# A change to a kernel

A Trainium2 kernel in raw Bass. Each change is traced through the code before it is run; then its result is given, and at the end why.

## The inputs

From the reference program:

~~~python
D_MODEL = 1024
BATCH = 1
SEQ = 512
DEPTH = 1
GRID_W = 64
D_CONV = 512
CONV_K = 31
NA_HEADS = 8
NA_HEAD_DIM = 64
D_NA = NA_HEADS * NA_HEAD_DIM
D_IN = 2 * D_CONV + 3 * D_NA
D_MIX = D_CONV + D_NA
WIN_H = 8
WIN_W = 16
QB = WIN_W
KBW = 2 * WIN_W
N_COL_BLOCKS = GRID_W // QB
N_EXPERTS = 32
TOP_K = 4
D_FF = D_MODEL
SWIGLU_LIMIT = 7.0
SWIGLU_ALPHA = 1.702
MOE_BLOCK = 128
EPS = 1e-5
kernel_name = "hybrid_conformer_conv_natten2d_moe_encoder"
_drawn_inputs = setup_inputs
def setup_inputs(seed: int = 0) -> dict:
    key = jax.random.key(seed)
    ks = jax.random.split(key, 22)
    def nrm(k, shape, scale):
        return jax.random.normal(k, shape, jnp.float32) * scale
    return {
        "x": nrm(ks[0], (BATCH, SEQ, D_MODEL), 1.0),
        "g_mix": 1.0 + nrm(ks[1], (DEPTH, D_MODEL), 0.02),
        "w_in": nrm(ks[2], (DEPTH, D_MODEL, D_IN), D_MODEL ** -0.5),
        "b_in": nrm(ks[3], (DEPTH, D_IN), 0.01),
        "conv_w": nrm(ks[4], (DEPTH, CONV_K, D_CONV), CONV_K ** -0.5),
        "conv_b": nrm(ks[5], (DEPTH, D_CONV), 0.01),
        "ln_g": 1.0 + nrm(ks[6], (DEPTH, D_CONV), 0.02),
        "ln_b": nrm(ks[7], (DEPTH, D_CONV), 0.01),
        "rpb": nrm(ks[8], (DEPTH, NA_HEADS, 2 * WIN_H - 1, 2 * WIN_W - 1), 0.02),
        "w_out": nrm(ks[9], (DEPTH, D_MIX, D_MODEL), D_MIX ** -0.5),
        "b_out": nrm(ks[10], (DEPTH, D_MODEL), 0.01),
        "g_ffn": 1.0 + nrm(ks[11], (DEPTH, D_MODEL), 0.02),
        "w_router": nrm(ks[12], (DEPTH, D_MODEL, N_EXPERTS), D_MODEL ** -0.5),
        "b_router": nrm(ks[13], (DEPTH, N_EXPERTS), 0.01),
        "w_gate": nrm(ks[14], (DEPTH, N_EXPERTS, D_MODEL, D_FF), D_MODEL ** -0.5),
        "b_gate": nrm(ks[15], (DEPTH, N_EXPERTS, D_FF), 0.01),
        "w_up": nrm(ks[16], (DEPTH, N_EXPERTS, D_MODEL, D_FF), D_MODEL ** -0.5),
        "b_up": nrm(ks[17], (DEPTH, N_EXPERTS, D_FF), 0.01),
        "w_down": nrm(ks[18], (DEPTH, N_EXPERTS, D_FF, D_MODEL), D_FF ** -0.5),
        "b_down": nrm(ks[19], (DEPTH, N_EXPERTS, D_MODEL), 0.01),
        "g_final": 1.0 + nrm(ks[20], (D_MODEL,), 0.02),
    }
def setup_inputs(seed=0):
    import zlib
    import numpy as np
    out = dict(_drawn_inputs(seed))
    spreads = {}
    factors = {'ln_b': 4.794,
     'rpb': 4.608,
     'b_gate': 8.0,
     'b_up': 8.0,
     'b_down': 8.0,
     'g_final': 8.702,
     'b_in': 2.667}
    for name, (base, spread) in spreads.items():
        noise = np.random.default_rng([zlib.crc32(name.encode()), seed]).standard_normal(out[name].shape)
        drawn = base * np.exp(spread * noise) if base else spread * noise
        out[name] = __import__('jax').numpy.asarray(drawn.astype(out[name].dtype))
    for name, factor in factors.items():
        out[name] = (out[name] * factor).astype(out[name].dtype)
    return out
~~~

## The kernel

This version passes the check below. Parts that the changes do not touch are left out, as marked.

~~~python
import numpy as np
import concourse.bass as bass
from concourse import mybir
from contextlib import ExitStack
F32 = mybir.dt.float32
F32R = mybir.dt.float32r
BF16 = mybir.dt.bfloat16
I32 = mybir.dt.int32
U32 = mybir.dt.uint32
ALU = mybir.AluOpType
ACT = mybir.ActivationFunctionType
AX = mybir.AxisListType
P = 128
SEQ, D_MODEL = 512, 1024
GRID_W, N_ROWS = 64, 8
QB = 16
NQ = GRID_W // QB
D_CONV, CONV_K = 512, 31
PAD = CONV_K // 2
HEADS, HEAD_DIM = 8, 64
WIN_H, WIN_W = 8, 16
N_EXPERTS, TOP_K, D_FF = 32, 4, 1024
# ... lines 23 to 27 left out
HALF = D_MODEL // 2
# ... lines 29 to 31 left out
CAP = 128
SMALL = CAP // 2
NO_TOKEN = 2 * SEQ
EXTRA = (SEQ - 1) // CAP
MAX_OVERFLOW = (SEQ * TOP_K - 1) // CAP
N_BLOCKS = N_EXPERTS + MAX_OVERFLOW
LATE = N_EXPERTS - 2
COLS = N_BLOCKS + 2 - N_BLOCKS % 2
# ... lines 40 to 47 left out
SILU_TOP = float(SWIGLU_ALPHA * SWIGLU_LIMIT / (1.0 + np.exp(-SWIGLU_ALPHA * SWIGLU_LIMIT)))
TAIL = 8 + PIECES * (N_EXPERTS - 1)
EXTRA_BASE = PIECES * N_EXPERTS
def encoder_kernel(nc, x, g_mix, w_in, b_in, conv_w, conv_b, ln_g, ln_b, rpb, w_out, b_out,
# ... lines 52 to 54 left out
    with ctx:
        def sem(name):
            return ctx.enter_context(nc.semaphore(name))
        rpb_pad = nc.dram_tensor("rpb_pad", [QB, HEADS * RPB_H + 1, RPB_PITCH], F32, kind="Internal").ap()
        xn2_rows = nc.dram_tensor("xn2_rows", [SEQ, D_MODEL], F32, kind="Internal").ap()
        y_rows = nc.dram_tensor("y_rows", [N_BLOCKS * CAP, D_MODEL], F32, kind="Internal").ap()
        free = [-(-nc.sbuf_base // 64) * 64]
        def area(name, shape, dt=F32):
            at = free[0]
            size = int(np.prod(shape[1:])) * (2 if dt == BF16 else 4)
            free[0] = at + -(-size // 128) * 128 if name == "area_u" else at + -(-size // 32) * 32
            return nc.alloc_sbuf_tensor_at(name, shape, dt, offset=at), at
        def sb(name, shape, dt=F32):
            return area(name, shape, dt)[0]
        def over(name, at, word, shape, dt=F32R):
            return nc.alloc_sbuf_tensor_at(name, shape, dt, offset=at + 4 * word)
        h = sb("h", [P, NQ, D_MODEL])
        ring, ring_at = area("ring", [P, UNITS, KD * HALF])
        area_a, a_at = area("area_a", [P, 4096])
        area_q, q_at = area("area_q", [P, 2048])
        area_k, k_at = area("area_k", [P, 2048])
        area_v, v_at = area("area_v", [P, 2048])
        area_u, u_at = area("area_u", [P, CC * (SEQ + 2 * PAD)])
        area_m, m_at = area("area_m", [P, 4096])
        area_t, t_at = area("area_t", [P, HEADS * 384])
# ... lines 80 to 83 left out
        bias_gu = over("bias_gu", v_at, 1024, [P, D_MODEL])
# ... lines 85 to 91 left out
        xS = over("xS", k_at, 0, [P, KD, 2, SMALL])
        hS = over("hS", m_at, 2048, [P, KD, 2, SMALL])
        bias_u = over("bias_u", t_at, 1024, [P, D_MODEL])
        fold_d = over("fold_d", m_at, 1024, [SMALL, D_MODEL])
        gate_rows = over("gate_rows", q_at, 512, [P, NQ, P])
        gate_cols = over("gate_cols", v_at, 128, [P, NQ, P])
# ... lines 98 to 103 left out
        blk_1h = over("blk_1h", t_at, NJ * CAP, [P, NJ, COLS + 4])
        iota_i = over("iota_i", m_at, 1024, [P, 384], I32)
        iota_u = area_m[:, 1408:1792]
        before = area_m[:, 1792:1920]
# ... lines 108 to 112 left out
        q0_high = over("q0_high", v_at, 1024, [P, KD, P])
        q_high = over("q_high", ring_at, 1 * 4096, [P, 4, KD, P])
        k_high = over("k_high", ring_at, 2 * 4096, [P, 4, KD, P])
        v_high = over("v_high", ring_at, 3 * 4096, [P, KD, HALF])
        win_low = [over(f"win_low{i}", ring_at, i * 4096, [P, KD, HALF]) for i in range(1, 6)]
        wout_low = [over(f"wout_low{i}", ring_at, p * 4096, [P, KD, HALF]) for i, p in enumerate((6, 1))]
        wout_high = [over(f"wout_high{i}", ring_at, p * 4096, [P, KD, HALF]) for i, p in enumerate((2, 3))]
# ... lines 120 to 134 left out
        v_sb = area_v[:, :].rearrange("p (n f) -> p n f", n=NQ)
        u_pad = area_u[:, :].rearrange("p (c t) -> p c t", c=CC)
        mixedT = area_m[:, 0:2048].rearrange("p (k t) -> p k t", k=CC)
# ... lines 138 to 143 stand in the diff
        mask = area_m[:, 3072:3072 + 768]
        sq = area_u[:, 0:2048].rearrange("p (b t) -> p b t", b=CC)
        ln_rs = area_a[:, 1024:1536]
        convT_out = [area_u[:, 512 * c:512 * (c + 1)] for c in range(CC)]
        T_mid = area_t[:, 0:2048].rearrange("p (h t) -> p h t", h=HEADS)
        v_mix = area_t[:, 2048:3072].rearrange("p (n f) -> p n f", n=2)
# ... lines 150 to 152 left out
        PT_sb = area_a[:, 0:512].rearrange("p (b t) -> p b t", b=2)
        O_sb = area_a[:, 512:1024]
        wr = area_t[:, 2048:2304].rearrange("p (k e) -> p k e", k=KD)
        br_row = area_t[:, 2304:2336]
        xn2 = area_a[:, :].rearrange("p (n d) -> p n d", n=NQ)
        xn2T = [a[:, :].rearrange("p (b k t) -> p b k t", b=2, k=KD) for a in (area_q, area_k)]
        gffn_row = area_v[:, 0:1024]
        gfin_row = area_a[:, 0:1024]
        down_stage = area_a[:, 0:1024]
# ... lines 162 to 164 left out
        ROW_BUFS, ROW_SEMS = len(row_buf), 6
        y_sb = area_m[:, 1024:2048]
        bias_stage = area_m[:, 3072:4096]
        g_silu = area_t[0:CAP, 0:1024]
# ... lines 169 to 175 left out
        junk_norm = [area_t[:, 0:1024], area_t[:, 1024:2048]]
        junk = area_t[:, 0:1024]
        y_tok = ring[:, :, :].rearrange("p s f -> p (s f)").rearrange("p (i d) -> p i d", d=D_MODEL)
        out_tile = [w_raw[10 + n // 2][:, (n % 2) * D_MODEL:(n % 2 + 1) * D_MODEL] for n in range(NQ)]
        rpb_tile = area_t[0:HEADS * RPB_H + 1, 2048:2048 + RPB_PITCH]
        neg_max, row_sum = (area_m[:, 3584 + 32 * i:3616 + 32 * i] for i in range(2))
        late_at = NJ * (CAP + COLS + 4)
        top_val = area_t[:, late_at:late_at + 32].rearrange("p (n j) -> p n j", n=NQ)
        top_idx = over("top_idx", t_at, late_at + 32, [P, NQ, 8], U32)
        chosen = over("chosen", t_at, late_at + 64, [P, NQ, N_EXPERTS], BF16)
        tok_tab = over("tok_tab", t_at, late_at + 128, [CAP, COLS], I32)
        gates = area_t[:, late_at + 128 + COLS:late_at + 144 + COLS].rearrange("p (n j) -> p n j", n=NQ)
# ... lines 188 to 193 stand in the diff
        slot_f, gate_of_rank, gate_extra = (area_t[:, 2128 + NJ * i:2128 + NJ * (i + 1)] for i in (1, 2, 3))
        earlier = area_t[:, 2128 + 4 * NJ:2128 + 4 * NJ + 64].rearrange("p (n a b) -> p n a b", n=NQ, a=TOP_K)
        picked_rank = area_t[:, 2128 + 5 * NJ + 64:2128 + 5 * NJ + 128].rearrange("p (n a b) -> p n a b", n=NQ, a=TOP_K)
        rank_j = area_t[:, 2128 + 4 * NJ + 64:2128 + 5 * NJ + 64]
        place_j, rank, first_j, extra_j, is_extra, blk, pos, tmp_j = (area_v[:, NJ * i:NJ * (i + 1)] for i in range(8))
# ... lines 199 to 203 left out
        packed_i, upper_i = (over(name, k_at, 304 + NJ * i, [P, NJ], I32) for i, name in enumerate(("packed_i", "upper_i")))
        parts_i = over("parts_i", k_at, 336, [P, 3, NJ], I32)
        counts, n_extra, first_extra = (area_q[:, 128 + 32 * i:160 + 32 * i] for i in range(3))
        ovf_exp_f = area_v[0:1, 768:768 + MAX_OVERFLOW]
        cum = area_v[:, 640:640 + 4 * N_EXPERTS].rearrange("p (b e) -> p b e", b=2)
        ident = sb("ident", [P, P])
        mean_w, mean_at = area("mean_w", [P, P])
        sel_in = over("sel_in", mean_at, 0, [P, CAP])
        shift_sel = over("shift_sel", v_at, 896, [P, P])
        is_expert = sb("is_expert", [P, N_EXPERTS])
        ones_b = sb("ones_b", [P, P], BF16)
        before_b = sb("before_b", [P, P], BF16)
        colT, col_at = area("colT", [P, 32])
        order = over("order", col_at, 0, [P, N_EXPERTS], I32)
        convT = sb("convT", [P, P])
        logits = convT[:, :].rearrange("p (n e) -> p n e", n=NQ)
        small = sb("small", [P, 24])
        bq = small[:, 0:4]
        p_int = sb("p_int", [P, 3], I32)
        c_flt = sb("c_flt", [P, 3])
        win_lo, win_hi = small[:, 12:15], small[:, 15:18]
        iota_f = sb("iota_f", [P, 128])
        thresholds, tok_id = small[:, 8:8 + EXTRA], small[:, 4:8]
        row_gate, row_tok = small[:, 0:2], small[:, 2:4]
        row_tile = small[:, 12:20].rearrange("p (b n) -> p b n", b=2)
        minus_half, eps_col, one_col = (small[:, 20 + i:21 + i] for i in range(3))
        ss = sb("ss", [P, 3 * NQ])
        ms = sb("ms", [P, 3 * NQ])
# ... lines 232 to 237 stand in the diff
        x_loaded = [sem(f"x_loaded{n}") for n in range(NQ)]
        win_loaded = [sem(f"win_loaded{i}") for i in range(5)]
        wout_loaded = [sem(f"wout_loaded{i}") for i in range(2)]
# ... lines 241 to 250 left out
        iotas_ready = sem("iotas_ready")
# ... lines 252 to 256 left out
        rstd_ready = sem("rstd_ready")
# ... lines 258 to 267 left out
        proj_done = sem("proj_done")
# ... lines 269 to 299 left out
        xn2_ready = sem("xn2_ready")
# ... lines 301 to 316 left out
        zeros_ready = sem("zeros_ready")
        overflow_ready = sem("overflow_ready")
        xg_loaded = sem("xg_loaded")
# ... lines 320 to 328 left out
        late_rows_known = sem("late_rows_known")
# ... lines 330 to 339 left out
        halves_zeroed = sem("halves_zeroed")
# ... lines 341 to 349 left out
        h_tok_ready = sem("h_tok_ready")
        h_transposed = sem("h_transposed")
        hT_high_ready = sem("hT_high_ready")
# ... lines 353 to 358 stand in the diff
        extra_back = [sem(f"extra_back{n}") for n in range(NQ)]
        extra_added = sem("extra_added")
        combined = sem("combined")
# ... lines 362 to 364 left out
        def row_bcast(ap, n, offset=0):
            return bass.AP(ap.tensor, ap.offset + offset, [[0, P], [1, n]])
# ... lines 367 to 399 left out
        def _(sp):
            for n in range(NQ):
                sp.dma_start(h[:, n, :], x_blocks[n]).then_inc(x_loaded[n], 16)
            sp.dma_start(stage[0:20, 0, :], b_in[0].rearrange("(c p) -> c p", p=P)).then_inc(stage_loaded, 16)
            sp.dma_start(stage[0:CONV_K * CC, 1, :],
                         conv_w[0].rearrange("k (c p) -> (k c) p", p=P)).then_inc(stage_loaded, 16)
            for n in range(NQ):
                sp.wait_ge(x_loaded[n], 16)
            for i, col in enumerate((1, 0, 2, 3, 4)):
                sp.dma_start(unit(1 + i), win_v[:, :, col * HALF:(col + 1) * HALF]).then_inc(win_loaded[i], 16)
            spare = y_rows[LATE * CAP:, :].rearrange("(p i) (j f) -> p (i j) f", p=CAP, f=HALF)
            sp.wait_ge(rpb_stored, 16 * QB)
            copy_size = (HEADS * RPB_H + 1) * RPB_PITCH
            for pair in range(HEADS // 2):
                if pair:
                    sp.wait_ge(tables_ready, 8 * pair)
                for r in range(N_ROWS):
                    start = (2 * pair * RPB_H + WIN_H - 1 - r) * RPB_PITCH + QB - 1
                    src = bass.AP(rpb_pad.tensor, rpb_pad.offset + start,
                                  [[copy_size - 1, QB], [RPB_H * RPB_PITCH, 2], [1, RUN]])
# ... lines 420 to 428 stand in the diff
            sp.dma_start(unit(1), wout_v[:, :, HALF:]).then_inc(wout_loaded[1], 16)
            sp.wait_ge(proj_done, 20)
# ... lines 431 to 436 stand in the diff
            sp.wait_ge(xn2_stored, 16 * NQ)
            sp.wait_ge(xn2_transposed, 2 * NQ)
            sp.wait_ge(xg_loaded, 16)
            for i in (7, 8, 9, 11):
                load(i, 0)
            def reload(i, e, at):
                sp.wait_ge(piece_used, at + 1)
                load(i, e)
            def expert_at(b):
                return sp.value_load(order[0:1, bass.ds(b, 1)], min_val=0, max_val=N_EXPERTS - 1)
            sp.wait_ge(order_ready, 1)
            second = expert_at(1)
            for i in range(GATE, DOWN):
                if i == UP:
                    sp.wait_ge(gate_rows_ready, 1)
                    load(10, 0)
                reload(i, second, i)
            with sp.Fori(0, N_EXPERTS - 2) as j:
# ... lines 455 to 461 left out
            for c in range(4):
                sp.wait_ge(piece_used, PIECES * (N_EXPERTS - 2) + 8 + UP + c + 1)
                sp.dma_start(w_raw[UP + c][:, :], piece_src(DOWN + c, final)).then_inc(raw_piece[UP + c], 16)
            trips = sp.value_load(n_ovf[0:1, 0:1], min_val=0, max_val=MAX_OVERFLOW)
            with sp.If(trips > 0):
                sp.wait_ge(late_added, NQ)
                with sp.Fori(0, trips) as t:
                    e = sp.value_load(ovf_exp[0:1, bass.ds(t, 1)], min_val=0, max_val=N_EXPERTS - 1)
                    for i in range(PIECES):
                        reload(i, e, EXTRA_BASE - PIECES + PIECES * t + i)
            for n in range(NQ):
                sp.wait_ge(final_ready, n + 1)
                sp.dma_start(out_blocks[n], out_tile[n]).then_inc(out_stored, 16)
            sp.wait_ge(out_stored, 16 * NQ)
        @block.gpsimd
        def _(pool):
# ... lines 478 to 486 left out
            g.affine_select(out=ident[:, :], in_=ident[:, :], compare_op=ALU.not_equal, fill=1.0,
                            base=0, pattern=[[-1, P]], channel_multiplier=1).then_inc(consts_ready, 1)
            g.affine_select(out=before, in_=before, compare_op=ALU.is_gt, fill=0.0,
                            base=0, pattern=[[1, P]], channel_multiplier=-1).then_inc(consts_ready, 1)
            g.memset(zeros, 0.0).then_inc(zeros_ready, 1)
            g.memset(rpb_tile[:, :], 0.0).then_inc(rpb_zeroed, 1)
            g.iota(iota_i[:, :], [[QB, 3], [1, QB], [0, N_ROWS]], base=0, channel_multiplier=0).then_inc(iotas_ready, 1)
            pool.wait_ge(consts_ready, 8)
            g.tensor_copy(before_b[:, :], before).then_inc(consts_ready, 1)
            g.iota(p_int[:, 0:1], [[0, 1]], base=0, channel_multiplier=1).then_inc(iotas_ready, 1)
            g.iota(iota_f[:, :], [[1, 128]], base=0, channel_multiplier=0,
                   allow_small_or_imprecise_dtypes=True).then_inc(iotas_ready, 1)
            g.iota(tok_id[:, :], [[P, NQ]], base=-NO_TOKEN, channel_multiplier=1,
                   allow_small_or_imprecise_dtypes=True).then_inc(iotas_ready, 1)
            g.iota(thresholds[:, :], [[CAP, EXTRA]], base=CAP, channel_multiplier=0,
                   allow_small_or_imprecise_dtypes=True).then_inc(iotas_ready, 1)
# ... lines 503 to 509 left out
                g.tensor_tensor(rstd[:, i:i + 1], ms[:, i:i + 1], minus_half[:, :], ALU.pow).then_inc(rstd_ready, 1)
            for n in range(NQ):
                pool.wait_ge(ss_ready, n + 1)
                rstd_of(n, ss_ready)
# ... lines 514 to 523 stand in the diff
            def gather(b, first_row=0):
                if not (isinstance(b, int) and b == 0):
                    g.tensor_copy(tok_now[:, :], tok_tab[:, bass.ds(b, 1)])
                    pool.drain()
                g.indirect_dma_start(out=xg[first_row:CAP, :], out_offset=None, in_=xn2_rows,
                                     in_offset=bass.IndirectOffsetOnAxis(ap=tok_now[0:CAP - first_row, 0:1], axis=0),
                                     bounds_check=SEQ - 1, oob_is_err=False).then_inc(xg_loaded, 16)
# ... lines 531 to 534 left out
            def select_in(e):
                g.tensor_copy(sel_in[:, :], is_expert[:, bass.ds(e, 1)].to_broadcast([P, CAP])).then_inc(sel_in_ready, 1)
            def select_half(e):
                g.tensor_copy(shift_sel[SMALL:, SMALL:], is_expert[SMALL:, bass.ds(e, 1)].to_broadcast([SMALL, SMALL])).then_inc(sel_in_ready, 1)
                pool.drain()
            def expert_at(b):
                return pool.value_load(order[0:1, bass.ds(b, 1)], min_val=0, max_val=N_EXPERTS - 1)
            def gather_next(b, first_row=0):
# ... lines 543 to 557 stand in the diff
            e = expert_at(1)
# ... lines 559 to 571 stand in the diff
                    pool.wait_ge(xg_transposed, N_EXPERTS)
                elif k < ROW_BUFS:
                    pool.wait_ge(piece_used, PIECES * (N_EXPERTS - 2) + 8 + GATE + (k - 1) // 2 + 1)
# ... lines 575 to 580 stand in the diff
                i = n * TOP_K + r
                g.indirect_dma_start(out=row_buf[k % ROW_BUFS], out_offset=None, in_=y_rows[0:(LATE if r else LATE - 1) * CAP, :],
                                     in_offset=bass.IndirectOffsetOnAxis(ap=slot_of_rank[:, i:i + 1], axis=0)).then_inc(rows_back[k % ROW_SEMS], 16)
            pool.wait_ge(overflow_ready, 2)
            trips = pool.value_load(n_ovf[0:1, 0:1], min_val=0, max_val=MAX_OVERFLOW)
            with pool.If(trips > 0):
                pool.wait_ge(late_added, NQ)
                gather_next(N_EXPERTS)
                with pool.Fori(0, trips) as t:
                    e = pool.value_load(ovf_exp[0:1, bass.ds(t, 1)], min_val=0, max_val=N_EXPERTS - 1)
                    pool.wait_ge(piece_used, EXTRA_BASE - PIECES + PIECES * t + UP + 1)
# ... lines 592 to 598 stand in the diff
                    g.indirect_dma_start(out=y_tok[:, i, :], out_offset=None, in_=y_rows,
                                         in_offset=bass.IndirectOffsetOnAxis(ap=slot[:, i:i + 1], axis=0)).then_inc(extra_back[i // TOP_K], 16)
            for n in range(NQ):
# ... lines 602 to 604 left out
        def _(act):
# ... lines 606 to 627 left out
            def win_high_part(g):
                loaded, high, _ = split_parts(g)
                act.wait_ge(win_loaded[4 if g >= 16 else groups[g][0] - 1], 16)
                if 4 <= g < 8:
                    act.wait_ge(proj_done, g - 3)
                elif 9 <= g < 16:
                    act.wait_ge(proj_done, 8)
                elif g >= 16:
                    act.wait_ge(proj_done, 12)
# ... lines 637 to 640 left out
            for c in range(CC):
                act.wait_ge(proj_done, 2 * c + 1)
# ... lines 643 to 650 left out
            for i in range(4):
                act.wait_ge(proj_done, 8 + i + 1)
# ... lines 653 to 658 left out
            for i in range(4):
                act.wait_ge(proj_done, 12 + i + 1)
# ... lines 661 to 667 left out
            def v_out(n):
                act.wait_ge(proj_done, 16 + n + 1)
# ... lines 670 to 684 left out
            act.wait_ge(y_stored, 16)
            act.wait_ge(halves_zeroed, 16)
# ... lines 687 to 777 left out
            act.wait_ge(xn2_transposed, 2 * NQ)
            for i in range(4):
                act.dma_start(down_stage[32 * i:32 * i + 32, :], b_down[0]).then_inc(bias_rows_loaded, 16)
# ... lines 781 to 796 stand in the diff
            def late_high_part(i, at, of):
                act.wait_ge(piece_used, at)
                s.activation(late_high[i][:, :], of[:, :], ACT.Identity, scale=row_gate[:, i:i + 1]).then_inc(late_high_ready, 1)
# ... lines 800 to 804 left out
            def silu_small(b, count):
                act.wait_ge(folded, count)
                s.activation(g_silu[SMALL:, :], pair[0][SMALL:CAP, :], ACT.Silu, scale=SWIGLU_ALPHA).then_inc(silu_done, 1)
            def turned():
                return pair[3][:, :].rearrange("p (b t) -> p b t", b=2)[:, :, 0:4 * CAP]
            def turned_small():
                return pair[3][:, :].rearrange("p (k t) -> p k t", k=KD)[:, :, SMALL:CAP]
# ... lines 812 to 823 left out
            def act_even(j, h, last=False):
                base = PIECES * j + 8
                for i in range(PIECES):
# ... lines 827 to 836 left out
                    if i == 0 and not (isinstance(j, int) and j == 0):
                        act.wait_ge(y_stored, 16 * j)
# ... lines 839 to 843 left out
                    if not last and i == UP:
                        if isinstance(j, int) and j == 0:
                            act.wait_ge(up_bias_moved, 16)
                        fold_copy(bias_gu[0:SMALL, :], pair[0], base + UP)
# ... lines 848 to 852 left out
                    if not last and i == DOWN:
                        fold_copy(bias_u[0:SMALL, :], pair[1], base + DOWN)
# ... lines 855 to 873 left out
            for i in range(DOWN):
                at = i + AHEAD
                high_part(at % DOWN, at // DOWN, at, RAW if at == DOWN else 0)
                if i == 3:
                    act.wait_ge(table_done, 2)
                    act.dma_start(bias_u[SMALL:, :].bitcast(F32), bias_gu[0:SMALL, :].bitcast(F32)).then_inc(up_bias_moved, 16)
# ... lines 880 to 884 left out
            with act.Fori(0, N_EXPERTS // 2 - 2) as jj:
                act_odd(2 * jj + 1)
                act_even(2 * jj + 2, jj + 1)
# ... lines 888 to 891 left out
            act.wait_ge(y_stored, 16 * (LATE + 1))
# ... lines 893 to 897 left out
            trips = act.value_load(n_ovf[0:1, 0:1], min_val=0, max_val=MAX_OVERFLOW)
# ... lines 899 to 921 left out
        def _(dve):
            v = nc.vector
            dve.wait_ge(iotas_ready, 5)
# ... lines 925 to 933 left out
            v.tensor_scalar(win_lo[:, 2:3], c_flt[:, 0:1], WIN_W / 2, float(QB), ALU.add, ALU.min).then_inc(mask_step, 3)
# ... lines 935 to 971 left out
            def glu(c):
                dve.wait_ge(proj_done, 2 * c + 2)
# ... lines 974 to 997 left out
            def tables(hd):
                if hd == 0:
                    dve.wait_ge(mask_step, 15)
                    dve.wait_ge(proj_done, 8)
# ... lines 1002 to 1042 left out
            def residual(n, half):
                dve.wait_ge(wout_done, 2 * n + half + 1)
                v.tensor_tensor(h[:, n, half * HALF:(half + 1) * HALF], h[:, n, half * HALF:(half + 1) * HALF],
# ... lines 1046 to 1059 left out
            def normalise(n):
# ... lines 1061 to 1066 left out
                v.tensor_tensor(O_sb.rearrange("p (h d) -> p h d", d=HEAD_DIM),
                                bank[7][:, :].rearrange("p (h d) -> p h d", d=HEAD_DIM),
                                row_inv[:, n * HEADS:(n + 1) * HEADS].unsqueeze(2).to_broadcast([P, HEADS, HEAD_DIM]),
# ... lines 1070 to 1098 left out
            for c in range(CC):
                dve.wait_ge(conv_high_ready, c + 1)
                v.tensor_tensor(conv_low[c][:, :], convT_out[c], conv_high[:, c, :].bitcast(F32),
                                ALU.subtract).then_inc(conv_low_ready, 1)
            def norm2(n):
                dve.wait_ge(rstd_ready, NQ + n + 1)
                v.scalar_tensor_tensor(xn2[:, n, :], h[:, n, :], rstd[:, NQ + n:NQ + n + 1], gffn_row,
                                       ALU.mult, ALU.mult).then_inc(xn2_ready, 1)
            def xn2T_first(n):
                dve.wait_ge(xn2_transposed, 2 * n + 1)
                v.tensor_copy(xn2T[n // 2][:, n % 2, 0:4, :],
                              bank[2 * (n % 2)][:, :].rearrange("p (k t) -> p k t", k=4)).then_inc(xn2T_dve, 1)
# ... lines 1111 to 1161 left out
            def wide(ap, n):
                return ap.unsqueeze(2).to_broadcast([ap.shape[0], ap.shape[1], n])
            def across(ap, n):
                return ap.unsqueeze(1).to_broadcast([ap.shape[0], n, ap.shape[1]])
# ... lines 1166 to 1174 left out
            with nc.allow_low_precision(reason="zeros and ones"):
                v.tensor_reduce(chosen[:, :, :], exp_1h.rearrange("p (n j) e -> p n e j", j=TOP_K), AX.X, ALU.add).then_inc(chosen_ready, 1)
            dve.wait_ge(chosen_ready, 1)
            v.tensor_tensor(first_tok[:, :, :], chosen[:, :, 0:1].to_broadcast([P, NQ, 2]), wide(tok_id[:, :], 2), ALU.mult)
            dve.wait_ge(rank_done, 1)
            v.tensor_tensor(first_pos[:, :, :], across(iota_f[:, 0:CAP], NQ),
                            bank[0][:, 0:NQ * 32].rearrange("p (n e) -> p n e", n=NQ)[:, :, 0:1].to_broadcast([P, NQ, CAP]),
                            ALU.is_equal).then_inc(onehots_ready, 1)
            then(v.tensor_copy(counts[:, :], bank[0][:, NQ * 32:NQ * 32 + 32]))
            then(v.scalar_tensor_tensor(key, counts[:, :], float(N_EXPERTS), iota_f[:, 0:N_EXPERTS], ALU.mult, ALU.add))
# ... lines 1185 to 1188 left out
            v.tensor_scalar(tok_now[:, :], bank[1][0:CAP, 0:1], float(NO_TOKEN), None, ALU.add).then_inc(table_ready, 1)
# ... lines 1190 to 1192 left out
            then(v.tensor_scalar(not_first, n_below, 0.5, None, ALU.is_gt))
# ... lines 1194 to 1309 left out
            def limit_up_small(b, count):
                dve.wait_ge(folded, count)
                v.tensor_scalar(u_lim[SMALL:, :], pair[1][SMALL:CAP, :], SWIGLU_LIMIT + 1.0, 1.0 - SWIGLU_LIMIT,
                                ALU.min, ALU.max).then_inc(u_limited, 1)
            def hidden_small(b):
# ... lines 1315 to 1317 left out
                v.scalar_tensor_tensor(h_tok[SMALL:, :], g_silu[SMALL:, :], SILU_TOP, u_lim[SMALL:, :],
# ... lines 1319 to 1362 left out
            def order_by_rank():
                by_tile = lambda ap: ap.rearrange("p (n j) -> p n j", n=NQ)
                inner = lambda ap: by_tile(ap).unsqueeze(2).to_broadcast([P, NQ, TOP_K, TOP_K])
                outer = lambda ap: by_tile(ap).unsqueeze(3).to_broadcast([P, NQ, TOP_K, TOP_K])
                ranked(v.scalar_tensor_tensor(slot_f, blk[:, :], float(CAP), pos[:, :], ALU.mult, ALU.add))
                ranked(v.tensor_tensor(gate_extra, flat_gates, is_extra[:, :], ALU.mult))
                ranked(v.tensor_tensor(earlier, outer(place_j[:, :]), inner(place_j[:, :]), ALU.is_gt))
                ranked(v.tensor_reduce(rank_j, earlier.rearrange("p n a b -> p (n a) b"), AX.X, ALU.add))
                ranked(v.tensor_scalar(tmp_j[:, :], blk[:, :], float(LATE), None, ALU.is_lt))
                ranked(v.tensor_tensor(flat_gates, flat_gates, tmp_j[:, :], ALU.mult))
                ranked(v.tensor_tensor(slot_f, slot_f, tmp_j[:, :], ALU.mult))
            def slots_by_rank():
                by_tile = lambda ap: ap.rearrange("p (n j) -> p n j", n=NQ)
                inner = lambda ap: by_tile(ap).unsqueeze(2).to_broadcast([P, NQ, TOP_K, TOP_K])
                ranks = iota_f[:, 0:TOP_K].unsqueeze(1).unsqueeze(3).to_broadcast([P, NQ, TOP_K, TOP_K])
# ... lines 1378 to 1396 left out
            known = [0]
            def know(ins):
                known[0] += 1
# ... lines 1400 to 1412 stand in the diff
            def add_row(k):
                r, n = row_order[k]
                i = n * TOP_K + r
# ... lines 1416 to 1422 left out
            def dve_pairs(first, end):
                with dve.Fori(first, end) as jj:
                    dve_odd(2 * jj + 1)
                    dve_even(2 * jj + 2, jj + 1)
# ... lines 1427 to 1455 left out
            trips = dve.value_load(n_ovf[0:1, 0:1], min_val=0, max_val=MAX_OVERFLOW)
            with dve.If(trips > 0):
# ... lines 1458 to 1461 left out
                with dve.Fori(0, trips) as t:
# ... lines 1463 to 1487 left out
        def _(pe):
# ... lines 1489 to 1512 left out
            for g in range(16):
# ... lines 1514 to 1523 left out
                last.then_inc(proj_done, 1)
            def project_v(n):
# ... lines 1526 to 1531 left out
                last.then_inc(proj_done, 1)
# ... lines 1533 to 1680 left out
            def table():
                pe.wait_ge(onehots_ready, 2 + NQ)
                pe.wait_ge(late_gates_ready, 4)
                for i in range(NJ):
                    last = t.matmul(bank[5][0:CAP, 0:COLS + 4], pos_1h[:, i, :], blk_1h[:, i, :], start=(i == 0), stop=(i == NJ - 1))
                last.then_inc(table_done, 1)
            def transpose_x(b):
                pe.wait_ge(xg_loaded, 16 * (b + 1))
# ... lines 1689 to 1698 left out
            def piece(i, at, high, low, to, opens=False):
                pe.wait_ge(low_ready, at + 1)
                for kk in range(KPP):
                    k = KPP * (i % 4) + kk
                    tok_high, tok_low = (m[:, k // 4, (k % 4) * CAP:(k % 4 + 1) * CAP] for m in (high, low))
                    for half in range(2):
                        cols = slice(kk * D_MODEL + half * HALF, kk * D_MODEL + (half + 1) * HALF)
# ... lines 1706 to 1710 left out
            def piece_small(i, at, both, to, opens=False):
                pe.wait_ge(low_ready, at + 1)
                for kk in range(KPP):
                    k = KPP * (i % 4) + kk
                    rows = both[:, k, :, :].rearrange("p a t -> p (a t)")
                    for half in range(2):
                        cols = slice(kk * D_MODEL + half * HALF, kk * D_MODEL + (half + 1) * HALF)
# ... lines 1718 to 1723 left out
            def fold(rows, to, count):
                pe.wait_ge(fold_copied, count)
                for half in range(2):
                    last = t.matmul(to[half], shift_sel[0:rows.shape[0], :], rows[:, half * HALF:(half + 1) * HALF], start=False, stop=True,
# ... lines 1728 to 1734 left out
            def add_bias(to, sel, rows):
                for half in range(2):
                    t.matmul(to[half], sel[:, :], rows[:, half * HALF:(half + 1) * HALF], start=True, stop=False)
            G_TO, U_TO, D_TO = ([bank[i][0:CAP, :], bank[i + 1][0:CAP, :]] for i in (0, 2, 4))
            def gate(b, base, turn=None, high=xT_high, low=xT_low, between=None, fold_down=None, small=False):
# ... lines 1740 to 1745 left out
                if not small:
                    add_bias(G_TO, sel_in[SMALL:, :], bias_gu[SMALL:, :])
                pe.wait_ge(xT_low_ready, b + 1)
                for i in range(4):
                    if small:
# ... lines 1751 to 1759 left out
            def up(b, base, high=xT_high, low=xT_low, between=None, fold_gate=None, small=False):
                if not (isinstance(b, int) and b == 0):
                    pe.wait_ge(u_limited, b)
                if isinstance(b, int) and b == 0:
                    add_bias(U_TO, sel_in[0:SMALL, :], bias_gu[0:SMALL, :])
                elif not small:
                    add_bias(U_TO, sel_in[SMALL:, :], bias_u[SMALL:, :])
                for i in range(4):
                    if small:
# ... lines 1769 to 1773 left out
                    if i == 1 and between is not None:
                        between()
            def down(b, base, place=DOWN, to=D_TO, turn=None, unstored=0, high=hT_high, low=hT_low, fold_up=None, small=False):
# ... lines 1777 to 1783 stand in the diff
                    if small:
                        piece_small(place + i, base + i, hS, to, opens=(i == 0))
                    else:
# ... lines 1787 to 1791 left out
            def pe_even(j, h):
                base = PIECES * j + 8
                gate(j + 1, base, turn=j, small=True, fold_down=None if isinstance(j, int) and j == 0 else 3 * h)
                up(j + 1, base + UP, small=True, fold_gate=3 * h + 1)
# ... lines 1796 to 1800 left out
            def pe_odd(j):
# ... lines 1802 to 1806 left out
                down(j, base + DOWN, small=True)
# ... lines 1808 to 1814 left out
            with pe.Fori(0, N_EXPERTS // 2 - 2) as jj:
                pe_odd(2 * jj + 1)
                pe_even(2 * jj + 2, jj + 1)
# ... lines 1818 to 1823 left out
            def open_tile(n, to):
                for half in range(2):
                    cols = slice(half * HALF, (half + 1) * HALF)
# ... lines 1827 to 1829 left out
            def close_tile(n, to):
                for half in range(2):
                    cols = slice(half * HALF, (half + 1) * HALF)
# ... lines 1833 to 1848 left out
            for n in range(NQ - 1):
                pe.wait_ge(combined, NQ + (TOP_K - 1) * (n + 1))
                for half in range(2):
                    cols = slice(half * HALF, (half + 1) * HALF)
# ... lines 1853 to 1855 left out
            trips = pe.value_load(n_ovf[0:1, 0:1], min_val=0, max_val=MAX_OVERFLOW)
            with pe.If(trips > 0):
                pe.wait_ge(late_added, NQ)
                transpose_x(N_EXPERTS)
                with pe.Fori(0, trips) as t_:
# ... lines 1861 to 1866 left out
                    down(b, base + DOWN, unstored=2)
# ... lines 1868 to 1884 left out
~~~

## The check

Each version is built for the chip and then run in the instruction-level simulator with its race detector on. The run must end, and the outputs must be finite and agree with the reference within bounds. A version can fail by a data race, a semaphore race, a deadlock, NaN or inf, wrong values, a read of memory that it has not written, or a refusal by the build. The simulator fills memory that was never written with NaN and refuses most reads of bytes that still belong to an earlier tile.

## Change 1, to the kernel above

~~~diff
--- before.py
+++ after.py
@@ -138,6 +138,7 @@
         xn_tile = area_q[:, :].rearrange("p (b d) -> p b d", b=2)
         gmix_row = area_k[:, 0:1024]
         zeros = area_t[:, 2112:2112 + HALF]
+        zero_rows = area_a[:, 2048:2048 + HALF]
         sg = area_v[:, 0:1024].rearrange("p (b t) -> p b t", b=2)
         stage = area_m[:, 0:1024].rearrange("p (s q) -> p s q", s=8)
         raw_bias = area_m[:, 2048:3072].rearrange("p (b t) -> p b t", b=2)
@@ -188,6 +189,9 @@
         gate_neg, gate_sum = (area_q[:, 416 + NQ * i:420 + NQ * i] for i in range(2))
         first_slot, pos_i, slot = (over(name, t_at, 2048 + NJ * i, [P, NJ], I32)
                                    for i, name in enumerate(("first_slot", "pos_i", "slot")))
+        place_tab = over("place_tab", v_at, 784, [CAP, COLS], I32)
+        place_base = area_v[:, 832:832 + COLS]
+        place_skip = area_t[0:CAP, 2320:2320 + COLS]
         ovf_exp = over("ovf_exp", t_at, 2048 + 3 * NJ, [1, MAX_OVERFLOW], I32)
         seen = area_t[0:1, 2320:2320 + MAX_OVERFLOW * N_EXPERTS].rearrange("p (b e) -> p b e", e=N_EXPERTS)
         slot_of_rank = over("slot_of_rank", t_at, 2128, [P, NJ], I32)
@@ -232,6 +236,7 @@
         rstd = sb("rstd", [P, 3 * NQ])
         row_inv = area_m[:, 3680:3712]
         tok_now = sb("tok_now", [CAP, 1], I32)
+        place_now = sb("place_now", [CAP, 1], I32)
         n_ovf = sb("n_ovf", [1, 1], I32)
         pair = [ctx.enter_context(nc.psum_tensor(f"pair{i}", [P, 1024], F32)) for i in range(4)]
         bank = [pair[i // 2][:, 512 * (i % 2):512 * (i % 2 + 1)] for i in range(8)]
@@ -353,6 +358,7 @@
         hT_low_ready = sem("hT_low_ready")
         y_ready = sem("y_ready")
         y_stored = sem("y_stored")
+        extra_stored = sem("extra_stored")
         rank_step = sem("rank_step")
         ranks_ready = sem("ranks_ready")
         rows_back = [sem(f"rows_back{k}") for k in range(ROW_SEMS)]
@@ -420,9 +426,7 @@
                     sp.dma_start(raw_bias[r::N_ROWS, :, :], src).then_inc(raw_loaded, 16)
                 if pair == 0:
                     sp.wait_ge(zeros_ready, 1)
-                    sp.dma_start(spare, zeros[0:CAP].unsqueeze(1).to_broadcast([CAP, spare.shape[1], spare.shape[2]])).then_inc(y_stored, 16)
-                    halves = y_rows[0:LATE * CAP, :].rearrange("(m s i) (j f) -> (i j) m s f", s=4, i=SMALL, f=HALF)[:, :, 2, :]
-                    sp.dma_start(halves, zeros.unsqueeze(1).to_broadcast([P, LATE // 2, HALF])).then_inc(halves_zeroed, 16)
+                    sp.dma_start(spare, zeros[0:CAP].unsqueeze(1).to_broadcast([CAP, spare.shape[1], spare.shape[2]])).then_inc(halves_zeroed, 16)
             def load(i, e):
                 sp.dma_start(w_raw[i][:, :], piece_src(i, e)).then_inc(raw_piece[i], 16)
             sp.wait_ge(proj_done, 12)
@@ -431,6 +435,11 @@
             sp.dma_start(unit(6), wout_v[:, :, 0:HALF]).then_inc(wout_loaded[0], 16)
             for i in range(3):
                 load(i, 0)
+            sp.wait_ge(zeros_ready, 2)
+            sp.wait_ge(halves_zeroed, 16)
+            sp.wait_ge(y_stored, 16)
+            blocks = y_rows[0:LATE * CAP, :].rearrange("(p i) (j f) -> p (i j) f", p=P, f=HALF)
+            sp.dma_start(blocks, zero_rows.unsqueeze(1).to_broadcast([P, blocks.shape[1], HALF])).then_inc(halves_zeroed, 16)
             sp.wait_ge(wout_done, 2 * NQ)
             for i in range(3, 7):
                 load(i, 0)
@@ -514,10 +523,15 @@
             pool.wait_ge(rpb_tile_loaded, 16)
             for c in range(QB):
                 pool.dma_start(rpb_pad[c], rpb_tile[:, :]).then_inc(rpb_stored, 16)
+            pool.wait_ge(zeros_ready, 1)
+            pool.dma_start(y_rows[0:1, :].rearrange("o (j f) -> o j f", f=HALF),
+                           zeros[0:1].unsqueeze(1).to_broadcast([1, 2, HALF])).then_inc(y_stored, 16)
             pool.wait_ge(xn_ready, NQ)
             pool.wait_ge(tables_ready, 4 * HEADS)
             for n in range(NQ):
                 pool.dma_start(h[:, n, :], row_bcast(b_out, D_MODEL), accum_op=ALU.add).then_inc(bout_added, 16)
+            pool.wait_ge(proj_done, 20)
+            g.memset(zero_rows, 0.0).then_inc(zeros_ready, 1)
             for n in range(NQ):
                 pool.wait_ge(ss2_ready, n + 1)
                 rstd_of(NQ + n, ss2_ready)
@@ -543,15 +557,30 @@
                 pool.wait_ge(xg_loaded, 16 * b)
                 pool.wait_ge(xg_transposed, b)
                 gather(b, first_row)
-            def pool_pass(j, small):
+            def store_used(b, first_row):
+                pool.wait_ge(y_ready, b + 1)
+                g.tensor_copy(place_now[:, :], place_tab[:, bass.ds(b, 1)])
+                pool.drain()
+                g.indirect_dma_start(out=y_rows, out_offset=bass.IndirectOffsetOnAxis(ap=place_now[0:CAP - first_row, 0:1], axis=0),
+                                     in_=y_sb[first_row:CAP, :], in_offset=None,
+                                     bounds_check=N_BLOCKS * CAP - 1, oob_is_err=False).then_inc(y_stored, 16)
+            def pool_pass(j, odd, small, stores=True):
                 gather_next(j + 2, SMALL if small else 0)
                 e = expert_at(j + 2)
+                pool.wait_ge(xg_loaded, 16 * (j + 3))
+                if odd:
+                    store_used(j - 1, 0)
+                    pool.wait_ge(y_stored, 16 * (j + 1))
                 pool.wait_ge(piece_used, PIECES * j + 8 + UP + 1)
-                pool.wait_ge(xg_loaded, 16 * (j + 3))
                 (select_half if small else select_in)(e)
+                if stores and not odd:
+                    store_used(j - 1, SMALL)
+                    pool.wait_ge(y_stored, 16 * (j + 1))
             g.memset(shift_sel[:, 0:SMALL].bitcast(F32), 0.0)
             g.tensor_copy(shift_sel[0:SMALL, SMALL:], ident[0:SMALL, 0:SMALL])
             select_in(0)
+            g.iota(place_base, [[2 * CAP, COLS // 2], [CAP + SMALL, 2]], base=0, channel_multiplier=1,
+                   allow_small_or_imprecise_dtypes=True).then_inc(iotas_ready, 1)
             pool.wait_ge(table_ready, 2)
             gather_next(1, SMALL)
             pool.wait_ge(order_ready, 1)
@@ -559,13 +588,17 @@
             pool.wait_ge(piece_used, UP + 1)
             pool.wait_ge(xg_loaded, 32)
             select_half(e)
-            with pool.Fori(0, N_EXPERTS // 2 - 2) as jj:
-                pool_pass(2 * jj, False)
-                pool_pass(2 * jj + 1, True)
-            pool_pass(N_EXPERTS - 4, False)
-            pool_pass(N_EXPERTS - 3, False)
+            pool_pass(0, odd=False, small=False, stores=False)
+            pool.wait_ge(late_rows_known, 3)
+            pool.wait_ge(halves_zeroed, 32)
+            pool_pass(1, odd=True, small=True)
+            with pool.Fori(1, N_EXPERTS // 2 - 2) as jj:
+                pool_pass(2 * jj, odd=False, small=False)
+                pool_pass(2 * jj + 1, odd=True, small=True)
+            pool_pass(N_EXPERTS - 4, odd=False, small=False)
+            pool_pass(N_EXPERTS - 3, odd=True, small=False)
             pool.wait_ge(ranks_ready, 1)
-            pool.wait_ge(halves_zeroed, 16)
+            pool.wait_ge(halves_zeroed, 32)
             for k, (r, n) in enumerate(row_order):
                 if k == 0:
                     pool.wait_ge(y_stored, 16 * (LATE - 1 + 1))
@@ -575,6 +608,7 @@
                 else:
                     pool.wait_ge(combined, k - ROW_BUFS + 1)
                 if k == NQ:
+                    store_used(N_EXPERTS - 3, SMALL)
                     pool.wait_ge(y_stored, 16 * (LATE + 1))
                 if k >= ROW_SEMS:
                     pool.wait_ge(rows_back[k % ROW_SEMS], 16 * (k // ROW_SEMS))
@@ -592,7 +626,8 @@
                     select_in(e)
                     gather_next(t + N_EXPERTS + 1)
                 pool.wait_ge(slot_ready, 1)
-                pool.wait_ge(y_stored, 16 * (trips + LATE + 1))
+                pool.wait_ge(y_stored, 16 * (LATE + 1))
+                pool.wait_ge(extra_stored, 16 * trips)
                 g.tensor_tensor(slot[:, :], first_slot[:, :], pos_i[:, :], ALU.add).then_inc(slot_ready, 1)
                 pool.wait_ge(slot_ready, 2)
                 for i in range(NJ):
@@ -781,16 +816,16 @@
             act.wait_ge(bias_rows_loaded, 128)
             s.copy(bias_d[:, :], down_stage).then_inc(bias_high, 1)
             def rows_out(b, at, unstored=0):
-                act.wait_ge(y_stored, 16 * (b + 1 - unstored))
+                act.wait_ge(y_stored, 16 * (LATE + 1 if unstored else b + 1))
                 act.wait_ge(piece_used, at)
                 s.copy(y_sb[0:CAP, :], pair[2][0:CAP, :]).then_inc(y_ready, 1)
-                act.wait_ge(y_ready, b + 1 - unstored)
-                act.dma_start(y_rows[bass.ds(b * CAP, CAP), :], y_sb[0:CAP, :]).then_inc(y_stored, 16)
+                if unstored:
+                    act.wait_ge(y_ready, b + 1 - unstored)
+                    act.dma_start(y_rows[bass.ds(b * CAP, CAP), :], y_sb[0:CAP, :]).then_inc(extra_stored, 16)
+                    act.wait_ge(extra_stored, 16 * (b + 1 - N_EXPERTS))
             def rows_out_small(b, count):
                 act.wait_ge(folded, count)
                 s.copy(y_sb[SMALL:CAP, :], pair[2][SMALL:CAP, :]).then_inc(y_ready, 1)
-                act.wait_ge(y_ready, b + 1)
-                act.dma_start(y_rows[bass.ds(b * CAP + SMALL, SMALL), :], y_sb[SMALL:CAP, :]).then_inc(y_stored, 16)
             def fold_copy(to, of, at):
                 act.wait_ge(piece_used, at)
                 s.copy(to, of[0:SMALL, :]).then_inc(fold_copied, 1)
@@ -1400,13 +1435,19 @@
                 ins.then_inc(late_rows_known, 1)
                 dve.wait_ge(late_rows_known, known[0])
             def late_onehots():
+                table_of_blocks = bank[5][0:CAP, 0:COLS]
+                dve.wait_ge(iotas_ready, 6)
+                know(v.tensor_scalar(place_skip, table_of_blocks, -0.5, float(N_BLOCKS * CAP), ALU.is_gt, ALU.mult))
+                know(v.tensor_scalar(place_skip[0:SMALL, 1::2], table_of_blocks[SMALL:CAP, 1::2], -0.5, float(N_BLOCKS * CAP),
+                                     ALU.is_gt, ALU.mult))
+                know(v.tensor_tensor(place_tab[:, :], place_skip, place_base, ALU.add))
                 know(v.tensor_reduce(row_gate, bank[5][:, COLS:COLS + 4].rearrange("p (b s) -> p b s", b=2), AX.X, ALU.add))
             def late_rows():
                 know(v.tensor_copy(row_tok, tok_tab[:, LATE:N_EXPERTS]))
                 for n in range(NQ):
                     know(v.tensor_scalar(row_tile[:, :, n], row_tok, -float(n * P), None, ALU.add))
             def late_columns():
-                dve.wait_ge(late_rows_known, 2 + NQ)
+                dve.wait_ge(late_rows_known, 5 + NQ)
                 dve.wait_ge(piece_used, TAIL - PIECES + DOWN + 1)
                 v.tensor_tensor(late_1h[:, :, :, :].rearrange("p b n t -> p (b n) t"), across(iota_f[:, :], 2 * NQ),
                                 wide(row_tile.rearrange("p b n -> p (b n)"), P), ALU.is_equal).then_inc(late_1h_ready, 1)
@@ -1777,7 +1818,7 @@
                 pe.wait_ge(hT_low_ready, b + 1)
                 if isinstance(b, int) and b == 0:
                     pe.wait_ge(gate_cols_ready, 1)
-                    pe.wait_ge(late_rows_known, 1)
+                    pe.wait_ge(late_rows_known, 4)
                 elif to is D_TO:
                     pe.wait_ge(y_ready, b - unstored)
                 for i in range(4):
~~~

### Trace

1. Hunks in order.
 - Names `zero_rows = area_a[:, 2048:2048 + HALF]`.
 - Names `place_tab` (area_v words 784 to 832), `place_base` (832 to 880) and `place_skip` (area_t 2320 to 2368).
 - Adds `place_now` (4 bytes of SBUF per partition, padded) and semaphore `extra_stored`.
 - SP: the `spare` store now increments `halves_zeroed`, and the half-block store goes. A store of `zero_rows` over blocks 0 to 29 is added and raises `halves_zeroed` to 32.
 - Pool: a zero store of row 0 gives the first `y_stored` 16. After `proj_done` 20 comes a memset of `zero_rows`, with `zeros_ready`.
 - Pool: `store_used` scatters y rows through `place_tab`. `pool_pass` is reordered, the first two passes are peeled, and there is an extra `place_base` iota.
 - Pool tail: store of block 29 at `k == NQ`, and waits on `y_stored` and `extra_stored`.
 - ACT: `rows_out` and `rows_out_small` no longer store, except for overflow blocks.
 - DVE: three new steps in `late_onehots`, with counts moved to 5 + NQ. PE waits for 4.

2. Constants. MAX_OVERFLOW is 2047 // 128 = 15, N_BLOCKS is 47, COLS is 47 + 2 - 1 = 48 and LATE is 30. NJ is NQ * TOP_K = 16, judging by its uses.

3. Place addresses. The iota `[[2 * CAP, COLS // 2], [CAP + SMALL, 2]]` gives 256m + p for block 2m, and 256m + 192 + p = 128(2m + 1) + 64 + p for block 2m + 1. An odd store uses `place_now[0:64]` with `y_sb[64:128]`, which matches the old target `b * CAP + SMALL`. Empty slots: `tok_id` has base -1024, so a used table entry is at most -513 and an empty one is 0. `is_gt -0.5` then adds 6016, past `bounds_check` 6015. For odd blocks the skip is taken from table rows 64 to 127, which fits `slot_f = blk * CAP + pos` with y at b * CAP + 64. The odd copy reads PSUM from partition 64 and writes SBUF from partition 0; it has one tensor input, so the same-quadrant rule for two SBUF inputs does not apply. The addresses agree.

4. Do the small names collide? In area_v, `ovf_exp_f` ends at 783, `shift_sel` starts at 896 and `gate_cols` ends at 640, so 784 to 880 lies between them. `gffn_row` covers 0 to 1024, but Pool already writes `shift_sel` in that row just before the new iota. `place_skip` shares words with `seen` and `picked_rank`, all DVE scratch. Each `know` is followed by `dve.wait_ge(late_rows_known, known[0])`, and `place_skip` is consumed two steps later. `blk_1h` also covers 2048 to 2880, but `place_skip` is computed from bank 5, the result of the table matmuls that read `blk_1h`. Some of the lines that define names are left out, so whether another name lies on area_v cannot be checked.

5. `late_rows_known`. `late_onehots` makes 4 increments and `late_rows` makes 1 + 4, a total of 9 = 5 + NQ. Pool waits for 3, the increment of `place_tab`; PE waits for 4, the one of `row_gate`. For `iotas_ready`, five printed increments precede the new sixth, and Pool issues it before its wait for `table_ready` 2, so DVE cannot be stuck on a Pool that waits for `table_ready` 2.

6. `y_stored` by hand. Row 0 gives 16. Pass 1 stores block 0 (to 32 = 16 * (1 + 1)), pass 2 stores block 1 (48), and pass 28 stores block 27 (464). Pass 29, with `odd=True`, stores block 28 (480), which is the `k == 0` wait 16 * 30. At `k == NQ`, block 29 gives 496 = 16 * 31. Every store is followed by its full wait, so only one is in flight. That protects `place_now` and keeps increments from mixing.

7. Could Pool and ACT wait on each other? `rows_out(b)` needs 16 * (b + 1), meaning stores up to b - 1. For block 2 that is 48, met by pass 2's `store_used(1, SMALL)`. That store needs `y_ready` 2, which `rows_out_small` gives after the fold in `gate(3)`. Pass 2 has already done its `select_in` before the store, so PE is not held by it. Before `rows_out_small(j - 1)`, ACT's `act.wait_ge(y_stored, 16 * j)` covers the store of block j - 2. No cycle shows.

8. Overflow. For b = 32, `rows_out` waits for 496, increments `y_ready` to 31 = b + 1 - 2, stores, and waits for `extra_stored` 16 * 1. Pool waits for `extra_stored` 16 * trips. The counts fit.

9. Zero stores. SP waits for `halves_zeroed` 16 and `y_stored` 16 before the large store, so row 0 and `spare` are finished and the increments to 32 are ordered. ACT's older `act.wait_ge(y_stored, 16)` and `act.wait_ge(halves_zeroed, 16)` still follow both reads of `zeros`. Pool waits for 32 before the first scatter, so the writes to y_rows are ordered.

10. What else owns the source of the large store? `xn2 = area_a[:, :].rearrange("p (n d) -> p n d", n=NQ)` covers all 4096 words, so `xn2[:, 2, 0:512]` is words 2048 to 2560, exactly `zero_rows`. `norm2(2)` writes it with `v.scalar_tensor_tensor(xn2[:, n, :], ...)` after `dve.wait_ge(rstd_ready, NQ + n + 1)`.

11. Is the DMA's read ordered before that write? `rstd_ready` NQ + 3 comes from Pool's `rstd_of`, issued after the memset. That orders the memset's issue, not SP's read. The read is complete only when `halves_zeroed` reaches 32. The previous maximum was 16, so no unchanged line can wait for 32. The diff's waits for 32 are on Pool, before `pool_pass(1, ...)` and before the row gathers. Both come after gathers of `xn2_rows`, far after `norm2`.

12. Could another chain close it? After the DMA, SP goes on to `sp.wait_ge(wout_done, 2 * NQ)` and loads, without waiting for the store. `norm2` needs `h` after the residual and `ss2_ready`, none of which depends on the store's end. Later loads on SP's queue do not help here: they stand behind `sp.wait_ge(wout_done, 2 * NQ)`, and no wait ahead of `norm2(2)` covers them; the Trainium skill's page on DMA says that a completion semaphore is the ordering a kernel has. The store moves 30 * 128 * 4096 bytes, about 15.7 MB, or over 36 µs at 436 GB/s, so the window is long. It also opens late, since the memset stands behind `tables_ready` 32 and the `b_out` accumulations are issued first. The WAR on area_a remains open.

13. Weighing. Counts, placement and overflow hold on the printed lines. The fault to expect is the unordered pair: SP's DMA read of `zero_rows` against DVE's write of `xn2[:, 2, :]`. It is met in `norm2`, before any expert block, and no wait in this version orders it. A wrong value would come only if the overlap really happened, and the detector should report the pair first. The forecast is a data race.

Verdict before the run: it fails with a data race (chance of passing: 10 in 100).

### Result

The version failed with a data race.

~~~text
RaceCondition: Single-core race (core 0)
WRITE(area_a_51) without proper synchronization with prior op READ(area_a_51) that updates halves_zeroed to 32, but this WRITE only waited on halves_zeroed >= 16. The prior op is SDMA packets on HWDGE queue of SP (qSPDynamicHW) engines 0,1,2,3,4,5,6,7,8,9,10,11,12,13,14,15 (#49 on engine 0).
Prior Instruction I-231 :  SP DMACopy wait:S[y_stored]>=16 out=[dt.float32@y_rows_set:[[512, 7680], [1, 1], [1, 512]]] in=[dt.float32@area_a_51_set+2048:[[4096, 128], [0, 60], [1, 512]]] queue=qSPDynamicHW mode=Copy oob_is_err=True cce_op=AluOpType.bypass single_packet=False ant_dge_precooked=False  update:S[halves_zeroed]+=16
Current Instruction I-2688 : DVE TensorScalarPtr wait:S[rstd_ready]>=7 out=[dt.float32@area_a_51_set+2048:[[4096, 128], [1, 1024]]] in=[dt.float32@h_49_set+2048:[[4096, 128], [1, 1024]], dt.float32@rstd_161_set+6:[[12, 128], [1, 1]], dt.float32@area_v_54_set:[[2048, 128], [1, 1024]]] op0=AluOpType.mult reverse0=False op1=AluOpType.mult reverse1=False apply_transpose=False is_tensor_scalar_addr=False is_scalar_tensor_tensor=True is_tensor_tensor_scan=False negate_second_output=False  update:S[xn2_ready]++1
~~~

## Trying a fix

Steps 10 to 12 found it: I-231 reads `zero_rows` (`area_a` +2048) and raises `halves_zeroed` to 32; I-2688, `norm2(2)` behind `rstd_ready` 7, had observed only 16. DVE must wait for 32 at that write alone; a wait there keeps the zero store.

~~~diff
--- before.py
+++ after.py
@@ -1138,4 +1138,6 @@
             def norm2(n):
                 dve.wait_ge(rstd_ready, NQ + n + 1)
+                if n == 2:
+                    dve.wait_ge(halves_zeroed, 32)
                 v.scalar_tensor_tensor(xn2[:, n, :], h[:, n, :], rstd[:, NQ + n:NQ + n + 1], gffn_row,
                                        ALU.mult, ALU.mult).then_inc(xn2_ready, 1)
~~~

Count 32 means both zero stores have ended, so `norm2(2)` can no longer overwrite their source. SP issues the store before its `wout_done` wait, and the store's printed waits need nothing from `norm2`, so no cycle is expected. The remaining risk lies after this point, which the failed run never reached: the scatters, the place table, left-out users of `area_v`, and the tail's deferred store of block 29. A pass is likelier than not. Chance of passing: 75 in 100.

The patched version passed the check.

The run confirms that the wait closes the race and that the counts end without deadlock; the patched version was not run on a chip. The patch cures the fault. It gives up the overlap of the large store with `norm2(2)` and DVE's later work. In the try, "their source" is too wide: of the two stores that count on `halves_zeroed`, only the large one reads `zero_rows`; the `spare` store reads `zeros` in area_t, which `norm2(2)` does not write.

## Why change 1 failed

Bytes that a DMA reads may be overwritten by a compute engine once the write is ordered, directly or through other waits, after a wait for the DMA's full completion count; here nothing else orders the two. The message reports that this wait is missing, and the Trainium skill's DMA page says that only the full count means that all the data has landed. Before the change the zero stores read `zeros` in area_t, outside `xn2`, and ACT waited for their counts.

On a chip the DMA could likewise copy `xn2` values into y_rows instead of zeros; whether that reaches the output is not run.

The trace in hindsight. The forecast was right. Steps 10 to 12 decided it, and they hold. Step 4 left open whether left-out lines name more of area_v, and step 7 relied partly on the unprinted order of ACT's body. The pass of the patched version, which keeps the place table, the store counts and the overflow path, supports both in the simulator only.

To carry over. When a change makes a DMA read a scratch slice that aliases a later buffer, find the wait on the DMA's full completion count that orders, directly or through other waits, the next compute write to the same bytes; ordering after the slice's fill does not cover the read.
